# A change to a kernel

A Trainium2 kernel in Tile. Each change is traced through the code before it is run; then its result is given, and at the end why.

## The inputs

From the reference program:

~~~python
D_MODEL = 1024
BATCH = 1
SEQ = 1024
DEPTH = 1
DEC_BATCH = 8
DEC_SEQ = 1
PAST_LEN = 256
PAGE_SIZE = 128
N_HEADS = 16
HEAD_DIM = 64
KV_HEADS = 4
Q_PER_KV = N_HEADS // KV_HEADS
ATTN_SCALE = HEAD_DIM ** -0.5
IDX_HEADS = 8
IDX_DIM = 64
IDX_SCALE = IDX_DIM ** -0.5
IDX_W_SCALE = IDX_HEADS ** -0.5
TOPK_MAX = 256
QBLK = 128
D_SGU = D_MODEL
SGU_GROUPS = 8
SGU_CH = D_SGU // SGU_GROUPS
CHUNK = 128
D_FF = 4 * D_MODEL
PLE_DIM = 256
EPS = 1e-6
IN_SPLITS = (N_HEADS * HEAD_DIM, KV_HEADS * HEAD_DIM, KV_HEADS * HEAD_DIM,
             IDX_HEADS * IDX_DIM, IDX_DIM, IDX_HEADS, D_SGU, D_SGU, D_MODEL, D_MODEL)
IN_WIDTH = sum(IN_SPLITS)
kernel_name = "dsa_gmlp_gated_hybrid_step"
_first_inputs = setup_inputs
_narrow_inputs = setup_inputs
~~~

The reference program's inputs, by name, type and shape:

~~~text
x_prompt: float32 [1, 1024, 1024]
x_sample: float32 [8, 1, 1024]
cache_k: float32 [1, 20, 128, 4, 64]
cache_v: float32 [1, 20, 128, 4, 64]
cache_kidx: float32 [1, 20, 128, 64]
page_table: int32 [8, 2]
p_prompt: float32 [1, 1, 1024, 256]
p_sample: float32 [1, 8, 1, 256]
g_mix: float32 [1, 1024]
w_in: float32 [1, 1024, 6216]
g_q: float32 [1, 64]
g_k: float32 [1, 64]
g_sgu: float32 [1, 1024]
w_s: float32 [1, 8, 128, 128]
b_s: float32 [1, 8, 128]
w_o: float32 [1, 1024, 1024]
g_ffn: float32 [1, 1024]
w_up: float32 [1, 1024, 4096]
w_down: float32 [1, 4096, 1024]
g_ple: float32 [1, 1024]
w_pg: float32 [1, 1024, 1024]
w_p: float32 [1, 256, 1024]
~~~

## The kernel

This version passes the check below. Parts that the changes do not touch are left out, as marked.

~~~python
from contextlib import ExitStack
import concourse.bass as bass
import concourse.tile as tile
from concourse import mybir
from concourse._compat import with_exitstack
from concourse.masks import make_identity
F32 = mybir.dt.float32
F32R = mybir.dt.float32r
I32 = mybir.dt.int32
AF = mybir.ActivationFunctionType
ALU = mybir.AluOpType
PSUM = bass.MemoryType.PSUM
DRAM = bass.MemoryType.DRAM
P = 128
D = 1024
S = 1024
NB = 8
T = S + NB
G = T // 3
KC = D // P
NT = S // P
HQ = 16
HKV = 4
HD = 64
HI = 8
PAST = 256
NPG = 2
LD = PAST + 1
TOPK = 256
TOPK_D = 64
FFB = 8
TH = T // 2
TQ = T // 4
DOWN = [FFB - 1] + list(range(FFB - 1))
EPS = 1e-6
NG, FILL = 2, 3.0
LAT, LAT2, SLACK, S_FIRST, T_LAST = 180.0, 60.0, 0.0, 1.5, 0.1
NSLOT = 37
AHEAD = {"q": -800.0, "k": -800.0, "v": -800.0, "ga": -800.0, "vb": -800.0, "u": -1500.0}
GROUP_NS = 3530.0
TAKEN = -3.2e38
FUTURE = -3.0e38
BETWEEN = -3.1e38
HIDE = -1e30
GROUPS = [(0, G), (G, 2 * G), (2 * G, 3 * G)]
LATE = [(TOPK, TOPK + (T - TOPK) // 2), (TOPK + (T - TOPK) // 2, T)]
class Counted:
    def __init__(self, eng, count):
        self._eng, self._count = eng, count
    def __getattr__(self, name):
        fn = getattr(self._eng, name)
        def call(*args, **kw):
            self._count(name, args, kw)
            return fn(*args, **kw)
        return call
@with_exitstack
def step_kernel(ctx, tc, xT, pT, w_in, w_o, w_up, w_down, w_pg, w_p, gv, gqk, wsT, b_s,
                cache_k, cache_v, cache_ki, pages, yT, kT, kiT, v_nat, vn_nat, vnsT):
    nc = tc.nc
    act, pool, sp = nc.scalar, nc.gpsimd, nc.sync
    clock = {"pe": 0.0, "dve": 0.0, "pump": False}
    def columns(ap):
        n = 1
        for d in ap.shape[1:]:
            n *= d
        return n
    def count_pe(name, args, kw):
        if name == "transpose":
            clock["pe"] += 108.0
        else:
            n = columns(args[2])
            clock["pe"] += n / 2.4 + 3.0 if args[2].dtype == F32R else max(n / 0.6, 215.0)
    def count_dve(name, args, kw):
        out = kw.get("in_values") if name == "match_replace" else kw.get("in_") if name == "max" else None
        if out is None:
            out = kw["out"] if "out" in kw else args[0]
        if not clock["pump"]:
            clock["dve"] = max(clock["dve"], clock["pe"])
        clock["dve"] += 1.05 * columns(out) + 70.0
    pe, dve = Counted(nc.tensor, count_pe), Counted(nc.vector, count_dve)
    cst = ctx.enter_context(tc.tile_pool(name="cst", bufs=1))
    big = ctx.enter_context(tc.tile_pool(name="slots", bufs=1))
    sml = ctx.enter_context(tc.tile_pool(name="small", bufs=1))
    ps = ctx.enter_context(tc.tile_pool(name="ps", bufs=1, space=PSUM))
    drm = ctx.enter_context(tc.tile_pool(name="drm", bufs=1, space=DRAM))
    ctx.enter_context(tc.manual_schedule())
    def slot(name, shape=(P, T), dt=F32):
        return big.tile(list(shape), dt, name=name, tag="s", bufs=NSLOT)
    def part(name):
        return big.tile([P, G], F32, name=name, tag="part", bufs=3)
    def wide(name, dt=F32):
        return big.tile([P, KC, T], dt, name=name, tag="wide", bufs=1)
    def small(name, shape, dt=F32, bufs=1):
        return sml.tile(list(shape), dt, name=name, tag=name, bufs=bufs)
    def bank(name):
        return ps.tile([P, 512], F32, name=name, tag="mm", bufs=4)
    def bank2(name):
        return ps.tile([P, 1024], F32, name=name, tag="big", bufs=2)
# ... lines 99 to 101 left out
    def later(n, fn):
        deferred.append([n, fn])
    def pump(ahead):
        clock["pump"] = True
        while background and clock["dve"] < clock["pe"] + GROUP_NS + ahead:
            try:
                if next(background[0]) is None:
                    break
            except StopIteration:
                background.pop(0)
        clock["pump"] = False
    paced = []
    tiny = []
    def drip():
        if tiny:
            tiny.pop(0)()
    def tick(ahead=None):
        for gen in list(paced):
            if next(gen, None) is None:
                paced.remove(gen)
        due = []
# ... lines 123 to 126 left out
        for d in due:
            deferred.remove(d)
            d[1]()
        while tiny:
            drip()
        if ahead is not None:
            pump(ahead)
    def flush():
        while deferred or tiny:
            while tiny:
                drip()
            tick()
    plan = [(w_in[c], KC, pool if c > 1 else dve) for c in range(w_in.shape[0])]
    plan += [(w_o[c], KC, dve) for c in range(KC)]
    plan += [(w_up[4 * f + c], KC, dve) for f in range(FFB) for c in (0, 2, 1, 3)]
    at_pg = len(plan)
    plan += [(w_pg[c], KC, dve) for c in range(KC)]
    pauses = (w_in.shape[0], at_pg)
    raws, halves = {}, {}
    at = [0]
    def load_weight(n):
        if n < len(plan) and n not in raws:
            src, k, _ = plan[n]
            raws[n] = slot("wraw", [P, k, P])
            sp.dma_start(out=raws[n], in_=src)
    def split_weight(n):
        if n < len(plan) and n not in halves:
            load_weight(n)
            _, k, eng = plan[n]
            hi = slot("whi", [P, k, P], F32R)
            lo = slot("wlo", [P, k, P], F32R)
            act.copy(hi, raws[n])
            eng.tensor_tensor(out=lo, in0=raws[n], in1=hi.bitcast(F32), op=ALU.subtract)
            halves[n] = (hi, lo)
    def weight():
        n = at[0]
        at[0] += 1
        split_weight(n)
        if n + 1 not in pauses:
            split_weight(n + 1)
            if n + 2 not in pauses:
                load_weight(n + 2)
        return halves.pop(n)
    def dense(A, groups=GROUPS, W=None, base=0):
        hi, lo = W or weight()
        n = len(A[0])
        for a, b in groups:
            p = bank("acc")
            for k in range(n):
                for w, x in ((hi, A[0]), (hi, A[1]), (lo, A[0])):
                    mm(p[:, :b - a], w[:, base + k, :], x[k][:, a:b],
                       start=(k == 0 and w is hi and x is A[0]), stop=(k == n - 1 and w is lo))
            yield a, b, p[:, :b - a]
    def dense_in_step(A, jobs, hook=None, lag=0, ks=range(KC)):
        n = len(A[0])
        for step in range(n + lag * (len(jobs) - 1)):
            for j, ((hi, lo), groups, outs) in enumerate(jobs):
                at_ = step - lag * j
                if not 0 <= at_ < n:
                    continue
                k = ks[at_]
                for w, x in ((hi, A[0]), (hi, A[1]), (lo, A[0])):
                    for (a, b), p in zip(groups, outs):
                        mm(p[:, :b - a], w[:, k, :], x[k][:, a:b],
                           start=(at_ == 0 and w is hi and x is A[0]), stop=(at_ == n - 1 and w is lo))
            if hook:
                hook(step)
        return [[(a, b, p[:, :b - a]) for (a, b), p in zip(groups, outs)] for _, groups, outs in jobs]
    def split_scaled(src, hi, lo, g):
        act.activation(hi, src, AF.Copy, scale=g)
        dve.scalar_tensor_tensor(out=lo, in0=src, scalar=g, in1=hi.bitcast(F32),
                                 op0=ALU.mult, op1=ALU.subtract)
    QT = T - 3 * 2 * P
    def token_sums(sq, sel, then, make, wait):
        p = make("hst")
        for j in range(4):
            mm(p[32 * j:32 * j + 32, :QT], sel, sq[:, 2 * P * j:2 * P * j + QT], start=True, stop=True)
        st = part("hss")
        act.copy(st[:, :QT], p[:, :QT])
        def turn():
            t = make("hsp")
            for n in range(2):
                pe.transpose(t[:, n * P:(n + 1) * P], st[:, n * P:(n + 1) * P], ident)
            pe.transpose(t[:NB, 2 * P:3 * P], st[:, 2 * P:QT], ident)
            then(t[:, :2 * P].rearrange("p (s j c) -> p j s c", s=2, j=4), t[:NB, 2 * P + 96:3 * P])
        wait(1, turn)
    def by_pairs(a):
        return a.rearrange("p (j s) -> p j s", s=2)
    def inv_rms(sq, n, name, then, make=bank2, wait=later):
        r = small(name, [P, NT + 1])
        pool.memset(r, 1.0)
        def power(prompt, new):
            dve.tensor_scalar(by_pairs(r[:, :NT]), prompt[:, :, :, 0], 1.0 / n, EPS, op0=ALU.mult, op1=ALU.add)
            dve.tensor_scalar(r[:NB, NT:], new[:, 0:1], 1.0 / n, EPS, op0=ALU.mult, op1=ALU.add)
            pool.tensor_tensor(out=r, in0=r, in1=half[:, :NT + 1], op=ALU.pow)
            then(r)
        token_sums(sq, ones, power, make, wait)
    def along_tokens(r, name):
        R = slot(name)
        p = bank2("rb")
        for t in range(NT):
            pe.transpose(p[:, t * P:(t + 1) * P], r[:, t:t + 1].to_broadcast([P, P]), ident)
        q = bank2("rbd")
        pe.transpose(q[:, :NB], r[:NB, NT:NT + 1].to_broadcast([NB, P]), ident[:NB, :NB])
        act.copy(R[:, :S], p)
        act.copy(R[:, S:], q[:, :NB])
        return R
    def across(out, col):
        n = col.shape[0]
        mm(out, col.to_broadcast([n, 64]), ident[:n, :n], start=True, stop=True)
# ... lines 237 to 239 left out
    sp.dma_start(out=raws[0][:, :FIRST], in_=w_in[0][:, :FIRST])
    gvt = cst.tile([P, 4, KC], F32, name="gvt")
    act.dma_start(out=gvt, in_=gv)
    for a, b in GROUPS:
        sp.dma_start(out=x0s[0][:, a:b], in_=xT[0][:, a:b])
    sp.dma_start(out=x0s[1], in_=xT[1])
    sp.dma_start(out=raws[0][:, FIRST:], in_=w_in[0][:, FIRST:])
    for k in range(2, KC):
        if k == W1_AT:
            load_weight(1)
        sp.dma_start(out=x0s[k], in_=xT[k])
    load_weight(2)
    gqkt = cst.tile([P, 2], F32, name="gqkt")
    sp.dma_start(out=gqkt, in_=gqk)
    ident = cst.tile([P, P], F32, name="ident")
    make_identity(nc, ident)
    ones = cst.tile([P, 32], F32, name="ones")
    pool.memset(ones, 1.0)
    half = cst.tile([P, 18], F32, name="half")
    pool.memset(half, -0.5)
    pair = cst.tile([P, 32], F32, name="pair")
# ... lines 261 to 264 left out
    for _ in range(WARM):
        mm(warm[:, :P], ident, ident, start=True, stop=True)
    halves[0] = slot("whi", [P, KC, P], F32R), slot("wlo", [P, KC, P], F32R)
    def split_first(ks):
        hi, lo = halves[0]
        act.copy(hi[:, ks], raws[0][:, ks])
        dve.tensor_tensor(out=lo[:, ks], in0=raws[0][:, ks], in1=hi[:, ks].bitcast(F32), op=ALU.subtract)
    def square_input(k):
        if k % 2:
            act.activation(x0s[k], x0s[k], AF.Square)
        else:
            pool.tensor_tensor(out=x0s[k], in0=x0s[k], in1=x0s[k], op=ALU.mult)
# ... lines 277 to 295 left out
    X = (xh, xl)
    gq8 = cst.tile([P, 1], F32, name="gq8")
# ... lines 298 to 306 left out
    def split_heads(q, a, b, p, then=None):
        for h in range(2):
            o = 64 * h
            act.copy(q[h][o:o + 64, a:b], p[o:o + 64])
        if then:
            then()
        for h in range(2):
            o, x = 64 * h, 64 - 64 * h
            dve.tensor_tensor(out=q[h][x:x + 64, a:b], in0=p[o:o + 64], in1=q[h][o:o + 64, a:b].bitcast(F32),
                              op=ALU.subtract)
    def index_queries(c, a, b, p):
        split_heads(qis[2 * c:2 * c + 2], a, b, p)
        if b == T:
            dve.tensor_copy(dqi[:, c, :], p[:, b - a - NB:])
    def input_norm():
        inv_rms(accsq, D, "r_x", lambda r: (norm.update(r=r), later(1, input_norm_along)))
    def input_norm_along():
        norm["R"] = along_tokens(norm["r"], "R_x")
        norm["r2"], norm["r2w"] = small("r2", [P, NT + 1]), small("r2w", [P, NT + 1])
        dve.tensor_tensor(out=norm["r2"], in0=norm["r"], in1=norm["r"], op=ALU.mult)
        dve.tensor_scalar(norm["r2w"], norm["r2"], HI ** -0.5 * HD ** -0.5, None, op0=ALU.mult)
        later(1, index_keys)
        later(2, index_weights)
    def index_keys():
        dve.tensor_tensor(out=kis[0:64, :], in0=kraw[0:64, :], in1=norm["R"][0:64, :], op=ALU.mult)
        sp.dma_start(out=kiT, in_=kis[0:64, :])
        pool.tensor_copy(kid, kis[0:64, S:])
        kih, kil = slot("kih", dt=F32R), slot("kil", dt=F32R)
        key_split.extend([kih, kil])
        act.copy(kih[0:64, :], kis[0:64, :])
        act.copy(kih[64:128, :], kis[0:64, :])
        dve.tensor_tensor(out=kil[0:64, :], in0=kis[0:64, :], in1=kih[0:64, :].bitcast(F32), op=ALU.subtract)
        act.copy(kil[64:128, :], kil[0:64, :].bitcast(F32))
    def index_weights():
        r2w = norm["r2w"]
        p = bank2("wit")
        for t in range(NT):
            pe.transpose(p[:, t * 64:(t + 1) * 64], kraw[64:128, t * P:(t + 1) * P], ident[64:128, 64:128])
        pe.transpose(p[:NB, 512:576], kraw[64:128, S:T], ident[64:128, 64:128])
        dve.tensor_tensor(out=wi[:, :NT, :], in0=p[:, :512].rearrange("p (t c) -> p t c", c=64)[:, :, :HI],
                          in1=r2w[:, :NT].unsqueeze(2).to_broadcast([P, NT, HI]), op=ALU.mult)
        dve.tensor_tensor(out=wi[:NB, NT, :], in0=p[:NB, 512:512 + HI],
                          in1=r2w[:NB, NT:].to_broadcast([NB, HI]), op=ALU.mult)
    at[0] = 2
# ... lines 351 to 363 left out
    r, R, r2 = norm["r"], norm["R"], norm["r2"]
# ... lines 365 to 367 left out
    def mask_tile(i):
        L = (i + 1) * P
        if i not in (2, 4):
            return slot("mask", [P, L])
        if not packs:
            packs[0] = slot("mask", [P, 1024])
        return packs[0][:, :L] if i == 2 else packs[0][:, 1024 - L:]
    def score_tiles(tiles):
        behind = None
        n = 0
        for i in tiles:
            L = (i + 1) * P
# ... lines 380 to 390 left out
                def behind(m=m, rl=rl, h=h, i=i, L=L):
                    if h == 0:
                        dve.tensor_scalar(m, rl, wi[:, i, h:h + 1], None, op0=ALU.mult)
                    else:
                        dve.scalar_tensor_tensor(out=m, in0=rl, scalar=wi[:, i, h:h + 1], in1=m,
                                                 op0=ALU.mult, op1=ALU.add)
                    if h == HI - 1:
                        pool.affine_select(out=m[:, L - P:], in_=m[:, L - P:], pattern=[[-1, P]],
                                           compare_op=ALU.is_ge, fill=FUTURE, base=0, channel_multiplier=1)
                        scored.add(i)
# ... lines 401 to 406 left out
    def take_round(m, rows=P):
        m8 = small("m8", [P, 8], bufs=4)
        dve.max(out=m8[:rows], in_=m)
        return lambda: dve.match_replace(out=m, in_to_replace=m8[:rows], in_values=m, imm_value=TAKEN)
    steps_done = {}
    def left(tiles):
        return TOPK // 4 + 2 - steps_done.get(tiles, 0)
    def take_tiles(tiles):
        while not all(i in scored for i in tiles):
            yield None
        for _ in range(TOPK // 8):
# ... lines 418 to 431 left out
    msgu_d = drm.tile([P, NT, T], F32, name="msgu_d")
    sga_d = drm.tile([P, NT, T], F32, name="sga_d")
    q_d = drm.tile([2, P, KC, S], F32, name="q_d")
    ks_d = drm.tile([HKV // 2, 2, P, S], F32, name="ks_d")
    def head_scale(sq, f, then=None):
        def sums():
            pool.memset(f, 1.0)
            token_sums(sq, pair, factor, bank, later)
        def factor(prompt, new):
            dve.tensor_tensor(out=f[:, :NT].rearrange("p (j s) h -> p j s h", s=2), in0=prompt[:, :, :, :2],
                              in1=by_pairs(r2[:, :NT]).unsqueeze(3).to_broadcast([P, NT // 2, 2, 2]), op=ALU.mult)
            dve.tensor_tensor(out=f[:NB, NT], in0=new[:, :2], in1=r2[:NB, NT:].to_broadcast([NB, 2]), op=ALU.mult)
            dve.tensor_scalar(f, f, 1.0 / HD, EPS, op0=ALU.mult, op1=ALU.add)
            pool.tensor_tensor(out=f, in0=f, in1=half.rearrange("p (t h) -> p t h", h=2), op=ALU.pow)
        def scale():
            dve.tensor_tensor(out=f, in0=f, in1=r.unsqueeze(2).to_broadcast([P, NT + 1, 2]), op=ALU.mult)
            if then:
                then()
# ... lines 450 to 453 left out
    def square_heads(c, sq, a, b, p):
        act.activation(sq[:, a:b], p, AF.Square)
        if b == T:
            act.copy(dq[:, c, :], p[:, S - a:])
# ... lines 458 to 514 left out
        sp.dma_start(out=v_nat[:S, c * P:(c + 1) * P].rearrange("(n p) c -> p n c", p=P), in_=vt)
# ... lines 516 to 521 left out
    def project_values():
        for c in range(HKV // 2):
            vr = slot("vr")
            for a, b, p in dense(X):
                act.copy(vr[:, a:b], p)
                tick(AHEAD["v"])
            later(3, lambda c=c, vr=vr: value_block(c, vr))
    od = small("od", [P, KC, NB])
    def decode():
        pt = small("pt", [P, NB * NPG], I32)
        sp.dma_start(out=pt, in_=bass.AP(tensor=pages.tensor, offset=pages.offset, ap=[[0, P], [1, NB * NPG]]))
# ... lines 533 to 536 left out
        def page(out, cache, j):
            pool.indirect_dma_start(out=out, out_offset=None, in_=cache,
                                    in_offset=bass.IndirectOffsetOnAxis(ap=idx[:, j:j + 1], axis=0))
# ... lines 540 to 551 left out
        wd = drm.tile([NB, HI], F32, name="wd")
        sp.dma_start(out=wd, in_=wi[:NB, NT, :])
        wc = small("wc", [NB * HI, 1])
        sp.dma_start(out=wc, in_=wd.rearrange("b (h o) -> (b h) o", o=1))
# ... lines 556 to 622 left out
        def gather(b, cache):
            pgs[b] = t = slot("pg", [P, 4, HKV * HD])
            for j in range(4):
                page(t[:, j, :], cache, b * NPG + j)
# ... lines 627 to 697 left out
        for _ in range(4):
# ... lines 699 to 718 left out
        sp.dma_start(out=sga_d[:, g, :], in_=sg)
# ... lines 720 to 733 left out
    sp.dma_start(out=wst, in_=wsT)
# ... lines 735 to 737 left out
    sp.dma_start(out=bh, in_=bass.AP(tensor=b_s.tensor, offset=b_s.offset, ap=[[0, P], [1, NT * P]]))
    later(4, lambda: act.activation(bh, bh, AF.Copy, scale=0.5))
    w00 = small("w00", [P, NT])
    sp.dma_start(out=w00, in_=bass.AP(tensor=wsT.tensor, offset=wsT.offset, ap=[[0, P], [P, NT]]))
# ... lines 742 to 745 left out
    def value_norm():
        inv_rms(vacc, D, "r_v", lambda r: (rv.__setitem__(0, r), later(1, more)))
        def more():
            pd = bank2("rvd")
            pe.transpose(pd[:, :NB], rv[0][:NB, NT:].to_broadcast([NB, P]), ident[:NB, :NB])
            act.copy(rvd, pd[:, :NB])
            mix_in(0)
    mixed = {}
    def mix_in(g):
        vg = vba[:, g, :]
        p = bank2("vt")
        for n in range(NT):
            pe.transpose(p[:, n * P:(n + 1) * P], vg[:, n * P:(n + 1) * P], ident)
        vn = slot("vn", [P, NT, P])
        dve.tensor_tensor(out=vn, in0=p.rearrange("p (n c) -> p n c", c=P),
                          in1=rv[0][:, :NT].unsqueeze(2).to_broadcast([P, NT, P]), op=ALU.mult)
        sp.dma_start(out=vn_nat[:, g * P:(g + 1) * P].rearrange("(n p) c -> p n c", p=P), in_=vn)
        dve.tensor_tensor(out=vnd[:, g, :], in0=vg[:, S:], in1=rvd, op=ALU.mult)
        later((1, 4, 2)[(g > 0) + (g == NT - 1)], lambda: mix_out(g, vn))
    def mix_out(g, vn):
        p = bank2("mix")
        for n in range(NT):
            mm(p[:, n * P:(n + 1) * P], vn[:, n, :], wst[:, g, :], start=True, stop=True)
        mixed[g] = mx = slot("mx")
        dve.scalar_tensor_tensor(out=mx[:, :S].rearrange("p (n t) -> p n t", t=P),
                                 in0=p.rearrange("p (n t) -> p n t", t=P), scalar=0.5,
                                 in1=bh[:, g, :].unsqueeze(1).to_broadcast([P, NT, P]),
                                 op0=ALU.mult, op1=ALU.add)
        dve.tensor_scalar(mx[:, S:], vnd[:, g, :], w00[:, g:g + 1], bh[:, g, 0:1], op0=ALU.mult, op1=ALU.add)
    khd, kld = {}, {}
    def load_keys(c):
        o = (c % 2) * 64
        for n, d in enumerate((khd, kld)):
            d[c] = slot("kh", [P, S], F32R)
            for x in (0, 64):
                sp.dma_start(out=d[c].bitcast(F32)[x:x + 64], in_=ks_d[c // 2, n, o:o + 64])
    qsts = {}
    def load_queries(i):
        qsts[i] = [slot("qst", [P, KC, P], F32R) for _ in range(2)]
        for h in range(2):
            sp.dma_start(out=qsts[i][h].bitcast(F32), in_=q_d[h, :, :, i * P:(i + 1) * P])
    order = [7, 0, 4, 3, 5, 1, 6, 2]
    us = {}
    def sgu_u(g):
        us[g] = u = slot("u")
        for a, b, p in dense(X):
            dve.tensor_tensor(out=u[:, a:b], in0=p, in1=R[:, a:b], op=ALU.mult)
            act.activation(u[:, a:b], u[:, a:b], AF.Gelu_apprx_tanh)
            tick(AHEAD["u"])
    def sgu_gate(g, groups=GROUPS, W=None):
        u, mx = us.pop(g), mixed.pop(g)
        for a, b, p in dense(X, groups, W):
            sg = part("sg")
            dve.tensor_tensor(out=sg, in0=p, in1=R[:, a:b], op=ALU.mult)
            act.activation(sg, sg, AF.Tanh, scale=0.5)
            dve.scalar_tensor_tensor(out=mx[:, a:b], in0=sg, scalar=1.0, in1=mx[:, a:b],
                                     op0=ALU.add, op1=ALU.mult)
            tick(AHEAD["u"])
        if groups is GROUPS:
            later(2, lambda: gate_out(g, u, mx))
        return u, mx
    def gate_out(g, u, mx):
        pool.tensor_tensor(out=u, in0=u, in1=mx, op=ALU.mult)
        sp.dma_start(out=msgu_d[:, g, :], in_=u)
# ... lines 810 to 825 left out
    sp.dma_start(out=vnsT, in_=vnd)
# ... lines 827 to 836 left out
        def __init__(self, eng, ns, fn, deps=(), prio=0.0, lag=0.0):
            self.eng = (eng,) if isinstance(eng, str) else eng
            self.ns = ns if isinstance(ns, tuple) else (ns,)
            self.fn, self.prio, self.lag = fn, prio, lag
            self.deps = [d for d in deps if d is not None]
            self.end = None
            self.on = None
            ops.append(self)
        def start(self, n, free):
            t = free[self.eng[n]]
            for d in self.deps:
                t = max(t, d.end + d.lag + (LAT if d.on != self.eng[n] else 0.0 if d.on == "PE" else LAT2))
            return t
    def emit():
        free = dict.fromkeys(engines, 0.0)
        todo = list(ops)
        while todo:
# ... lines 854 to 864 left out
            o.fn(engines[o.on])
            todo.remove(o)
        return max(free.values())
    prev = None
    for a, b in GROUPS[NG:]:
        rest = {}
        def project(eng, k, a, b, rest):
            if k == 0:
                rest["p"] = bank("acc")
            hi, lo = W_last
            for w, x in ((hi, X[0]), (hi, X[1]), (lo, X[0])):
                mm(rest["p"][:, :b - a], w[:, k, :], x[k][:, a:b], start=(k == 0 and w is hi and x is X[0]),
                   stop=(k == KC - 1 and w is lo))
        def scaled(eng, a, b, rest):
            rest["sg"] = part("sg")
            eng.tensor_tensor(out=rest["sg"], in0=rest["p"][:, :b - a], in1=R[:, a:b], op=ALU.mult)
        def gate(eng, rest):
            eng.activation(rest["sg"], rest["sg"], AF.Tanh, scale=0.5)
        def times(eng, a, b, rest):
            eng.scalar_tensor_tensor(out=mx_last[:, a:b], in0=rest["sg"], scalar=1.0, in1=mx_last[:, a:b],
                                     op0=ALU.add, op1=ALU.mult)
        for k in range(KC):
            prev = Op("PE", 441.0, lambda e, k=k, a=a, b=b, rest=rest: project(e, k, a, b, rest), [prev], FILL)
        o = Op("DVE", 430.0, lambda e, a=a, b=b, rest=rest: scaled(e, a, b, rest), [prev], -9.0)
        o = Op("ACT", 380.0, lambda e, rest=rest: gate(e, rest), [o], -9.0)
# ... lines 890 to 896 left out
    for tiles in pairs:
        rounds = [i for i in tiles if i not in done]
        if rounds:
            gen = takers[tiles]
# ... lines 901 to 909 left out
    def query_ops(i, deps, prio):
        q_ops[i] = [Op("SP", 120.0, lambda e: load_queries(i), deps, prio, lag=3000.0 if deps else 6000.0)]
    def unit_ops(n, i, c):
        L = (i + 1) * P
# ... lines 914 to 920 left out
        def load(eng):
            env["ga"], env["ms"] = small("ga", [P, 2, P], bufs=3), small("ms", [P, 2, P], bufs=3)
            eng.dma_start(out=env["ga"], in_=sga_d[:, 2 * c:2 * c + 2, cols])
            eng.dma_start(out=env["ms"], in_=msgu_d[:, 2 * c:2 * c + 2, cols])
        ld = Op("SP", 120.0, load, [back3, gated_out if c == HKV - 1 else None], prio, lag=3000.0)
        def scores(eng, hs):
            room = bank2("sc")
            for n, h in enumerate(hs):
                p = env["sc", h] = room[:, 512 * n:] if n else room
                lhs = qsts[i][h % 2][:, 2 * c + h // 2, :]
                for a in range(0, L, 512):
                    b = min(L, a + 512)
                    mm(p[:, a:b], lhs, khd[c][:, a:b], start=True, stop=False)
                    mm(p[:, a:b], lhs, kld[c][:, a:b], start=False, stop=True)
        def masked(eng, h):
            if h == 0:
                env["mx"], env["sum"] = small("mx4", [P, 8], bufs=4), small("sm4", [P, 4], bufs=4)
            if h % per == 0:
                env["room"] = slot("p", [P, per, L])
            s = env["room"][:, h % per, :]
            env["p"].append(s)
            eng.tensor_tensor_reduce(out=s, in0=env["sc", h][:, :L], in1=mask[i], scale=1.0, scalar=FUTURE,
                                     op0=ALU.add, op1=ALU.max, accum_out=env["mx"][:, h:h + 1])
        def bias(eng, h):
            sc = s_q[:, 2 * c + h // 2, i, h % 2:h % 2 + 1]
            eng.scalar_tensor_tensor(out=env["mx"][:, 4 + h:5 + h], in0=env["mx"][:, h:h + 1], scalar=-1.0, in1=sc,
                                     op0=ALU.mult, op1=ALU.mult)
        def exponential(eng, h):
            s = env["p"][h]
            sc = s_q[:, 2 * c + h // 2, i, h % 2:h % 2 + 1]
            eng.activation(s, s, AF.Exp, bias=env["mx"][:, 4 + h:5 + h], scale=sc, accum_out=env["sum"][:, h:h + 1])
        exps = []
        some = 2 if L <= 512 else 1
# ... lines 954 to 964 left out
        def inverse(eng):
            rc = small("rc4", [P, 4], bufs=2)
            eng.reciprocal(rc, env["sum"])
            env["rx"] = small("rx", [P, 4, 64], bufs=1)
            eng.tensor_copy(env["rx"], rc.unsqueeze(2).to_broadcast([P, 4, 64]))
        iv = Op("DVE", 430.0, inverse, exps + [back2], prio + 0.2)
        def along(eng):
            env["po"] = bank("po")
            for a in range(2):
                eng.transpose(env["po"][:, 256 + a * P:256 + (a + 1) * P],
                              env["rx"][:, 2 * a:2 * a + 2].rearrange("p a b -> p (a b)"), ident)
        def gated(eng):
            env["g2"] = small("g2", [P, 2, P], bufs=2)
            eng.tensor_tensor(out=env["g2"], in0=env["po"][:, 256:].rearrange("p (a t) -> p a t", a=2),
                              in1=env["ga"], op=ALU.mult)
        al = Op("PE", 220.0, along, [iv, back2], prio + 0.2)
        gt = Op("DVE", 340.0, gated, [al, ld], prio + 0.2)
        def turn(eng, j):
            env["pp", j] = pp = bank("pp")
            for h in range(4):
                eng.transpose(pp[:, h * P:(h + 1) * P], env["p"][h][:, j * P:(j + 1) * P], ident)
        def keep(eng, j):
            env["pt", j] = pt = big.tile([P, 2, 2, P], F32, name="pt", tag="pt", bufs=3)
            src = env["pp", j].rearrange("p (a b t) -> p a b t", a=2, b=2)
            if eng is act:
                eng.copy(pt, src)
            else:
                eng.tensor_copy(pt, src)
        def values(eng, j):
            pt = env["pt", j]
            for h in range(2):
                mm(env["po"][h * 64:(h + 1) * 64, :256], vts[c // 2][:, j, (c % 2) * HD:(c % 2 + 1) * HD],
                   pt[:, :, h, :], start=(j == 0), stop=(j == i))
# ... lines 998 to 1007 left out
        def merge(eng):
            eng.tensor_tensor(out=env["g2"], in0=env["po"][:, :256].rearrange("p (a t) -> p a t", a=2),
                              in1=env["g2"], op=ALU.mult)
        def add(eng):
            eng.tensor_tensor(out=m[:, 2 * c:2 * c + 2, cols], in0=env["g2"], in1=env["ms"], op=ALU.add)
        mg = Op("DVE", 340.0, merge, [pv_ops[-1]], prio - 0.5)
        ends.append(Op("Pool", 700.0, add, [mg], prio))
    for n, (i, c) in enumerate(units):
        if i not in q_ops:
            query_ops(i, [lasts[n - 4]] if n >= 4 else [], n - 8.0)
        unit_ops(n, i, c)
    def new_rows(eng):
        ga, ms = small("gad", [P, KC, NB]), small("msd", [P, KC, NB])
        sp.dma_start(out=ga, in_=sga_d[:, :, S:])
        sp.dma_start(out=ms, in_=msgu_d[:, :, S:])
        eng.tensor_tensor(out=od, in0=od, in1=ga, op=ALU.mult)
        eng.tensor_tensor(out=m[:, :, S:], in0=od, in1=ms, op=ALU.add)
    new = Op("Pool", 500.0, new_rows, [lasts[2], gated_out], 2.0)
    Op("SP", 60.0, lambda e: load_weight(at[0]), [lasts[-8]], 0.0)
    mh, ml = [None] * KC, [None] * KC
    def m_hi(eng, k):
        mh[k] = slot("mh", dt=F32R)
        eng.copy(mh[k], m[:, k, :])
    def m_lo(eng, k):
        ml[k] = slot("ml", dt=F32R)
        eng.tensor_tensor(out=ml[k], in0=m[:, k, :], in1=mh[k].bitcast(F32), op=ALU.subtract)
    sw = Op("ACT", 950.0, lambda e: split_weight(at[0]), [lasts[-5]], len(units) - 5.0, lag=1000.0)
    for k in range(KC):
        done_ = [e for e, (i, c) in zip(ends, units) if c == k // 2] + [new]
        hi = Op("ACT", 960.0, lambda e, k=k: m_hi(e, k), done_ + [sw], len(units) - 4.0 + k // 2 + 1.5)
        Op("DVE", 1150.0, lambda e, k=k: m_lo(e, k), [hi], len(units) - 4.0 + k // 2 + 1.5)
    emit()
    x1_d = drm.tile([P, KC, T], F32, name="x1_d")
# ... lines 1041 to 1043 left out
    for k in range(KC):
        sp.dma_start(out=x1[k], in_=xT[k])
    def in_step(A, hook=None, W=None, ks=range(KC)):
        return dense_in_step(A, [(W or weight(), GROUPS, [bank("acc") for _ in GROUPS])], hook, ks=ks)[0]
    class Norm:
        def __init__(self, gi, name, x):
            self.gi, self.name, self.x = gi, name, x
            self.hi, self.lo = [None] * KC, [None] * KC
            self.acc = slot("acc")
            self.n = 0
        def square(self, k):
            self.n += 1
            if self.n == 1:
                act.activation(self.acc, self.x[k], AF.Square)
            else:
                sq = slot("sq")
                act.activation(sq, self.x[k], AF.Square)
                eng = dve if self.n == KC else pool
                eng.tensor_tensor(out=self.acc, in0=self.acc, in1=sq, op=ALU.add)
        def split(self, k):
            self.hi[k], self.lo[k] = slot("nh", dt=F32R), slot("nl", dt=F32R)
            split_scaled(self.x[k], self.hi[k], self.lo[k], gvt[:, self.gi, k:k + 1])
        def keep(self, r):
            self.r = r
        def hook(self, k):
            if k == 3:
                inv_rms(self.acc, D, "r_" + self.name, self.keep, wait=lambda n, fn: setattr(self, "turn", fn))
            if k == 4:
                self.turn()
            if k == KC - 1:
                self.R = along_tokens(self.r, "R_" + self.name)
    M = (mh, ml)
    n1 = Norm(2, "1", x1)
    for k in range(KC):
        for a, b, p in (dense(M) if k else in_step(M, W=W0)):
            dve.tensor_tensor(out=x1[k][:, a:b], in0=p, in1=x1[k][:, a:b], op=ALU.add)
        sp.dma_start(out=x1_d[:, k, :], in_=x1[k])
        if k < 6:
            n1.square(k)
            n1.split(k)
    for k in (6, 7):
        n1.split(k)
        n1.square(k)
    X1 = (n1.hi, n1.lo)
    h_d = drm.tile([FFB - 1, 7, 2, P, 2, TH], F32, name="h_d")
    e_d = drm.tile([P, KC, T], F32, name="e_d")
    hw = wide("hw")
    own_ops = {}
    pieces = []
    def operands(f, j, row):
        b11, b12 = hw[:, row, :TH], hw[:, row, TH:]
        b21, b22 = hw[:, row + 1, :TH], hw[:, row + 1, TH:]
        t1, t2 = hw[:, row + 2, :TH], hw[:, row + 2, TH:]
        t3, t4 = hw[:, row + 3, :TH], hw[:, row + 3, TH:]
        def less(out, x, y):
            return lambda: dve.tensor_tensor(out=out, in0=x, in1=y, op=ALU.subtract)
        def keep(i, src):
            def piece():
                op = slot("hop", [P, 2, TH], F32R)
                act.copy(op[:, 0], src)
                dve.tensor_tensor(out=op[:, 1], in0=src, in1=op[:, 0].bitcast(F32), op=ALU.subtract)
                if f == DOWN[0]:
                    own_ops[i, j] = op
                else:
                    sp.dma_start(out=h_d[f, i, :, :, j, :].rearrange("h p t -> p h t"), in_=op.bitcast(F32))
            return piece
        return [keep(0, b11), less(t1, b12, b11), keep(1, t1), keep(2, b21), keep(3, b22), less(t3, b22, b12),
                keep(4, t3), less(t2, b22, t1), keep(5, t2), less(t4, b21, t2), keep(6, t4)]
    for f in range(FFB):
        for j in range(2):
            row = 4 * j
            for q, c in enumerate((j, j + 2)):
                h = hw[:, row + q, :]
                for a, b, p in (dense(X1) if f + j + q else in_step(X1, n1.hook)):
                    z = part("z")
                    act.activation(z, p, AF.Relu)
                    pool.tensor_tensor(out=h[:, a:b], in0=z, in1=z, op=ALU.mult)
                    for _ in range(2):
                        if pieces:
                            pieces.pop(0)()
            while pieces:
                pieces.pop(0)()
            pieces = operands(f, j, row)
    R2 = n1.R
    pool.tensor_tensor(out=R2, in0=R2, in1=R2, op=ALU.mult)
    def embed(g, between=None):
        ph, pl = [], []
        for k in range(2):
            e = slot("pe")
            sp.dma_start(out=e, in_=pT[k])
            h, l = slot("ph", dt=F32R), slot("pl", dt=F32R)
            act.copy(h, e)
            dve.tensor_tensor(out=l, in0=e, in1=h.bitcast(F32), op=ALU.subtract)
            ph.append(h)
            pl.append(l)
        raw = slot("pwraw", [P, 4, 2, P])
        hi, lo = slot("pwhi", [P, 4, 2, P], F32R), slot("pwlo", [P, 4, 2, P], F32R)
        sp.dma_start(out=raw, in_=w_p[4 * g:4 * g + 4].rearrange("c p k m -> p c k m"))
        act.copy(hi, raw)
        dve.tensor_tensor(out=lo, in0=raw, in1=hi.bitcast(F32), op=ALU.subtract)
        def project():
            for n in range(4):
                e = slot("e")
                for a, b, p in dense((ph, pl), W=(hi[:, n], lo[:, n])):
                    act.activation(e[:, a:b], p, AF.Copy, scale=0.5)
                sp.dma_start(out=e_d[:, 4 * g + n, :], in_=e)
        return project
    steps = [(f, o) for f in DOWN for o in range(4)]
    draw, dhalf, ds = {}, {}, {}
    def down_load(n):
        if n < len(steps):
            f, o = steps[n]
            draw[n] = slot("draw", [P, 4, 2, P])
            sp.dma_start(out=draw[n], in_=w_down[f, o])
    def down_sums(n):
        if n < len(steps):
            w = draw[n]
            a11, a12, a22, a21 = (w[:, q] for q in range(4))
            ds[n] = s_ = slot("ds", [P, 4, 2, P])
            pool.tensor_tensor(out=s_[:, 0], in0=a21, in1=a22, op=ALU.add)
            pool.tensor_tensor(out=s_[:, 1], in0=s_[:, 0], in1=a11, op=ALU.subtract)
            pool.tensor_tensor(out=s_[:, 2], in0=a11, in1=a21, op=ALU.subtract)
            pool.tensor_tensor(out=s_[:, 3], in0=a12, in1=s_[:, 1], op=ALU.subtract)
    def down_hi(n, part_):
        if n < len(steps):
            src = ds[n] if part_ else draw[n][:, :3]
            k = 4 if part_ else 3
            hi = slot("dhi", [P, k, 2, P], F32R)
            act.copy(hi, src)
            dhalf[n, part_] = [hi, None]
    def down_lo(n, part_):
        if n < len(steps):
            src = ds.pop(n) if part_ else draw[n][:, :3]
            k = 4 if part_ else 3
            hi = dhalf[n, part_][0]
            lo = slot("dlo", [P, k, 2, P], F32R)
            dve.tensor_tensor(out=lo, in0=src, in1=hi.bitcast(F32), op=ALU.subtract)
            dhalf[n, part_][1] = lo
    ops = {DOWN[0]: own_ops}
    def load_op(f, i):
        if f is None:
            return
        hl = [slot("hop", [P, 2, TH], F32R) for _ in range(2)]
        for h in range(2):
            sp.dma_start(out=hl[h].bitcast(F32), in_=h_d[f, i, h])
        d = ops.setdefault(f, {})
        for j in range(2):
            d[i, j] = (hl[0][:, j], hl[1][:, j])
    def right(f, i, j):
        op = ops[f][i, j]
        return op if isinstance(op, tuple) else (op[:, 0], op[:, 1])
    class Pair:
        def __init__(self, name, one):
            self.one = one
            if one:
                t = bank2(name)
                self.at = [t[:, 512 * s:512 * s + TQ] for s in range(2)]
                self.all = t.rearrange("p (s c) -> p s c", s=2)[:, :, :TQ]
            else:
                self.at = [bank(name)[:, :TQ] for _ in range(2)]
        def to(self, out, first):
            views = [(out.rearrange("p (s c) -> p s c", s=2), self.all)] if self.one else \
                [(out[:, TQ * s:TQ * s + TQ], self.at[s]) for s in range(2)]
            for o, p in views:
                if first:
                    act.copy(o, p)
                else:
                    dve.tensor_tensor(out=o, in0=p, in1=o, op=ALU.add)
    def product(n, f, i, w, pair, start):
        hi, lo = dhalf[n, w[0]]
        hi, lo = hi[:, w[1]], lo[:, w[1]]
        for j in range(2):
            xh, xl = right(f, i, j)
            for l, x in ((hi, xh), (hi, xl), (lo, xh)):
                for s in range(2):
                    mm(pair.at[s], l[:, j, :], x[:, TQ * s:TQ * s + TQ],
                       start=(start and j == 0 and l is hi and x is xh),
                       stop=(j == 1 and l is lo), skip_group_check=not start)
    A11, A12, A22 = (0, 0), (0, 1), (0, 2)
    S1, S2, S3, S4 = (1, 0), (1, 1), (1, 2), (1, 3)
    down_load(0)
    down_load(1)
    first_embed = embed(0)
    down_sums(0)
    for part_ in range(2):
        down_hi(0, part_)
        down_lo(0, part_)
    first_embed()
    while pieces:
        pieces.pop(0)()
    acc = wide("acc")
    u2s = [slot("u2", [P, 2, TH]) for _ in range(2)]
    n2 = None
    for n, (f, o) in enumerate(steps):
        down_load(n + 2)
        first, last = f == DOWN[0], f == DOWN[-1]
        follows = None if last else DOWN[DOWN.index(f) + 1]
        c11, d12 = acc[:, 2 * o, :TH], acc[:, 2 * o, TH:]
        c21, c22 = acc[:, 2 * o + 1, :TH], acc[:, 2 * o + 1, TH:]
        u2 = u2s[o // 2][:, o % 2]
        if o == 1:
            for i in range(2):
                load_op(follows, i)
        if last and o == 0:
            n2 = Norm(3, "2", [acc[:, 2 * (k % 4) + k // 4, :] for k in range(KC)])
        if last:
            xr = [slot("xr") for _ in range(2)]
            for h in range(2):
                sp.dma_start(out=xr[h], in_=x1_d[:, o + 4 * h, :])
        def free(i):
            if o == 3 and i > 1:
                load_op(follows, i)
        a = Pair("pa", True)
        product(n, f, 0, A11, a, True)
        a.to(u2, first)
        d = Pair("pd", True)
        product(n, f, 1, S1, d, True)
        d.to(c22, first)
        down_sums(n + 1)
        down_hi(n + 1, 0)
        product(n, f, 2, A12, a, False)
        a.to(c11, first)
        free(2)
        product(n, f, 3, S4, d, False)
        d.to(d12, first)
        free(3)
        down_lo(n + 1, 0)
        down_hi(n + 1, 1)
        c = Pair("pc", False)
        product(n, f, 4, S3, c, True)
        c.to(c22, False)
        free(4)
        b = Pair("pb", False)
        product(n, f, 5, S2, b, True)
        b.to(u2, False)
        free(5)
        down_lo(n + 1, 1)
        product(n, f, 6, A22, c, False)
        c.to(c21, first)
        free(6)
        dhalf.pop((n, 0))
        dhalf.pop((n, 1))
        draw.pop(n)
        if o == 3:
            ops.pop(f)
        if last:
            dve.tensor_tensor(out=d12, in0=d12, in1=u2, op=ALU.add)
            both = acc[:, 2 * o + 1, :].rearrange("p (s c) -> p s c", s=2)
            dve.tensor_tensor(out=both, in0=both, in1=u2.unsqueeze(1).to_broadcast([P, 2, TH]), op=ALU.add)
            for h in range(2):
                k = o + 4 * h
                x = n2.x[k]
                dve.tensor_tensor(out=x, in0=x, in1=R2, op=ALU.mult)
                (pool if o < 3 else dve).tensor_tensor(out=x, in0=x, in1=xr[h], op=ALU.add)
                n2.square(k)
            for k in ((), (0, 4), (1, 5), ())[o]:
                n2.split(k)
    last_embed = embed(1)
    load_weight(at_pg)
    load_weight(at_pg + 1)
    for k in (2, 6, 3, 7):
        n2.split(k)
    split_weight(at_pg)
    last_embed()
    X2 = (n2.hi, n2.lo)
    x2 = n2.x
    for k in range(KC):
        e = slot("e")
        sp.dma_start(out=e, in_=e_d[:, k, :])
        z = slot("y")
        for a, b, p in (dense(X2) if k else in_step(X2, n2.hook, ks=[0, 4, 1, 5, 2, 6, 3, 7])):
            dve.tensor_tensor(out=z[:, a:b], in0=p, in1=n2.R[:, a:b], op=ALU.mult)
            act.activation(z[:, a:b], z[:, a:b], AF.Tanh, scale=0.5)
            dve.scalar_tensor_tensor(out=z[:, a:b], in0=z[:, a:b], scalar=1.0, in1=e[:, a:b],
                                     op0=ALU.add, op1=ALU.mult)
            eng = dve if k == KC - 1 else pool
            eng.tensor_tensor(out=z[:, a:b], in0=z[:, a:b], in1=x2[k][:, a:b], op=ALU.add)
            if k == KC - 1:
                sp.dma_start(out=yT[k][:, a:b], in_=z[:, a:b])
        if k < KC - 1:
            sp.dma_start(out=yT[k], in_=z)
def kernel(x_prompt, x_sample, cache_k, cache_v, cache_kidx, page_table, p_prompt, p_sample, g_mix, w_in,
           g_q, g_k, g_sgu, w_s, b_s, w_o, g_ffn, w_up, w_down, g_ple, w_pg, w_p):
    import numpy as np
    import concourse.bacc as bacc
    from concourse.bass_utils import run_bass_kernel_spmd
    def lay(a):
        return np.ascontiguousarray(np.asarray(a))
    def chunks(w):
        k, m = w.shape
        return lay(w.reshape(k // P, P, m // P, P).transpose(2, 1, 0, 3))
    def feature_major(a, b):
        a = np.concatenate([np.asarray(a).reshape(S, -1), np.asarray(b).reshape(NB, -1)], 0)
        return lay(a.T.reshape(-1, P, T))
# ... lines 1338 to 1344 left out
    w_in_t = chunks(np.concatenate([first, wqi, wq, wk, wv, wga, wvb] + ugb, 1))
    wd = np.asarray(w_down)[0].reshape(FFB, 2, 2, P, 2, 4, P).transpose(0, 5, 3, 4, 1, 2, 6)
    wd = np.stack([wd[:, :, :, a, b] for a, b in ((0, 0), (0, 1), (1, 1), (1, 0))], 3)
    gvec = np.stack([np.asarray(g)[0].reshape(KC, P) for g in (g_mix, g_sgu, g_ffn, g_ple)], 0)
    ins = {
# ... lines 1350 to 1358 left out
        "gqk": lay(np.stack([np.tile(np.asarray(g)[0], 2) for g in (g_q, g_k)], 1)),
# ... lines 1360 to 1371 left out
    args = {n: nc.dram_tensor(n, a.shape, mybir.dt.from_np(a.dtype), kind="ExternalInput").ap()
            for n, a in ins.items()}
    args.update({n: nc.dram_tensor(n, s, F32, kind="ExternalOutput").ap() for n, s in outs.items()})
# ... lines 1375 to 1377 left out
    def token_major(a):
        return np.asarray(a).reshape(-1, T).T
# ... lines 1380 to 1389 left out
~~~

## The check

Each version is built for the chip and then run in the instruction-level simulator with its race detector on. The run must end, and the outputs must be finite and agree with the reference within bounds. A version can fail by a data race, a semaphore race, a deadlock, NaN or inf, wrong values, a read of memory that it has not written, or a refusal by the build. The simulator fills memory that was never written with NaN and refuses most reads of bytes that still belong to an earlier tile. Tile gives a tile its slot at its first write; tiles of one tag take their slots in the order in which the code first writes them, while other ready work may be reordered; a deadlock over slots is found when the kernel is built. The race detector takes semaphore waits and drains, with what follows from them, as order. Queue order serves between TensorE's matmuls and transposes, except in the row-tile case below; on another engine it does not order a compute instruction's write after an earlier compute instruction's read, whatever the distance. It also counts as data races, when nothing orders them, two engines on one PSUM bank and 32-partition quadrant, reads included; two matmuls from different row tiles of one tiling mode into one bank and quadrant; and two Pool instructions in which different Q7 cores both read or both write the same 16 partitions, the cores being counted from each operand's start partition. A wait on an engine's compute instruction covers its earlier compute instructions. Most reads of SBUF or PSUM bytes last written under another tensor's name are refused, padding included.

## Change 1, to the kernel above

~~~diff
--- before.py
+++ after.py
@@ -32,6 +32,7 @@
 TH = T // 2
 TQ = T // 4
 DOWN = [FFB - 1] + list(range(FFB - 1))
+X1_AT = 12
 EPS = 1e-6
 NG, FILL = 2, 3.0
 LAT, LAT2, SLACK, S_FIRST, T_LAST = 180.0, 60.0, 0.0, 1.5, 0.1
@@ -1109,24 +1110,7 @@
             return piece
         return [keep(0, b11), less(t1, b12, b11), keep(1, t1), keep(2, b21), keep(3, b22), less(t3, b22, b12),
                 keep(4, t3), less(t2, b22, t1), keep(5, t2), less(t4, b21, t2), keep(6, t4)]
-    for f in range(FFB):
-        for j in range(2):
-            row = 4 * j
-            for q, c in enumerate((j, j + 2)):
-                h = hw[:, row + q, :]
-                for a, b, p in (dense(X1) if f + j + q else in_step(X1, n1.hook)):
-                    z = part("z")
-                    act.activation(z, p, AF.Relu)
-                    pool.tensor_tensor(out=h[:, a:b], in0=z, in1=z, op=ALU.mult)
-                    for _ in range(2):
-                        if pieces:
-                            pieces.pop(0)()
-            while pieces:
-                pieces.pop(0)()
-            pieces = operands(f, j, row)
-    R2 = n1.R
-    pool.tensor_tensor(out=R2, in0=R2, in1=R2, op=ALU.mult)
-    def embed(g, between=None):
+    def embed(g):
         ph, pl = [], []
         for k in range(2):
             e = slot("pe")
@@ -1141,13 +1125,13 @@
         sp.dma_start(out=raw, in_=w_p[4 * g:4 * g + 4].rearrange("c p k m -> p c k m"))
         act.copy(hi, raw)
         dve.tensor_tensor(out=lo, in0=raw, in1=hi.bitcast(F32), op=ALU.subtract)
-        def project():
-            for n in range(4):
-                e = slot("e")
-                for a, b, p in dense((ph, pl), W=(hi[:, n], lo[:, n])):
-                    act.activation(e[:, a:b], p, AF.Copy, scale=0.5)
-                sp.dma_start(out=e_d[:, 4 * g + n, :], in_=e)
-        return project
+        def project(n):
+            e = slot("e")
+            for a, b, p in dense((ph, pl), W=(hi[:, n], lo[:, n])):
+                act.activation(e[:, a:b], p, AF.Copy, scale=0.5)
+                yield
+            sp.dma_start(out=e_d[:, 4 * g + n, :], in_=e)
+        return [project(n) for n in range(4)]
     steps = [(f, o) for f in DOWN for o in range(4)]
     draw, dhalf, ds = {}, {}, {}
     def down_load(n):
@@ -1179,6 +1163,27 @@
             lo = slot("dlo", [P, k, 2, P], F32R)
             dve.tensor_tensor(out=lo, in0=src, in1=hi.bitcast(F32), op=ALU.subtract)
             dhalf[n, part_][1] = lo
+    for f in range(FFB):
+        for j in range(2):
+            row = 4 * j
+            for q, c in enumerate((j, j + 2)):
+                h = hw[:, row + q, :]
+                for a, b, p in (dense(X1) if f + j + q else in_step(X1, n1.hook)):
+                    z = part("z")
+                    dve.tensor_tensor(out=z, in0=p, in1=n1.R[:, a:b], op=ALU.mult)
+                    act.activation(z, z, AF.Relu)
+                    pool.tensor_tensor(out=h[:, a:b], in0=z, in1=z, op=ALU.mult)
+                    for _ in range(2):
+                        if pieces:
+                            pieces.pop(0)()
+                if f == FFB - 1 and j and not q:
+                    first_embed = embed(0)
+                    down_load(0)
+                    down_load(1)
+                    down_sums(0)
+            while pieces:
+                pieces.pop(0)()
+            pieces = operands(f, j, row)
     ops = {DOWN[0]: own_ops}
     def load_op(f, i):
         if f is None:
@@ -1221,14 +1226,14 @@
                        stop=(j == 1 and l is lo), skip_group_check=not start)
     A11, A12, A22 = (0, 0), (0, 1), (0, 2)
     S1, S2, S3, S4 = (1, 0), (1, 1), (1, 2), (1, 3)
-    down_load(0)
-    down_load(1)
-    first_embed = embed(0)
-    down_sums(0)
-    for part_ in range(2):
-        down_hi(0, part_)
-        down_lo(0, part_)
-    first_embed()
+    for n in range(2):
+        pieces.pop(0)()
+    halving = [lambda i=i, part_=part_: i(0, part_) for part_ in range(2) for i in (down_hi, down_lo)]
+    for block in first_embed:
+        for _ in block:
+            for todo in (halving, pieces):
+                if todo:
+                    todo.pop(0)()
     while pieces:
         pieces.pop(0)()
     acc = wide("acc")
@@ -1246,13 +1251,16 @@
                 load_op(follows, i)
         if last and o == 0:
             n2 = Norm(3, "2", [acc[:, 2 * (k % 4) + k // 4, :] for k in range(KC)])
-        if last:
-            xr = [slot("xr") for _ in range(2)]
-            for h in range(2):
-                sp.dma_start(out=xr[h], in_=x1_d[:, o + 4 * h, :])
+        add_x1 = n - X1_AT if 0 <= n - X1_AT < KC else None
+        if add_x1 is not None:
+            xr = slot("xr")
+            r = (add_x1 + 4) % KC
+            sp.dma_start(out=xr, in_=x1_d[:, r // 2 + 4 * (r % 2), :])
         def free(i):
             if o == 3 and i > 1:
                 load_op(follows, i)
+        if last and o:
+            n2.split(o - 1)
         a = Pair("pa", True)
         product(n, f, 0, A11, a, True)
         a.to(u2, first)
@@ -1267,6 +1275,8 @@
         product(n, f, 3, S4, d, False)
         d.to(d12, first)
         free(3)
+        if last and o:
+            n2.split(o + 3)
         down_lo(n + 1, 0)
         down_hi(n + 1, 1)
         c = Pair("pc", False)
@@ -1284,27 +1294,28 @@
         dhalf.pop((n, 0))
         dhalf.pop((n, 1))
         draw.pop(n)
+        if add_x1 is not None:
+            pool.tensor_tensor(out=acc[:, r, :], in0=acc[:, r, :], in1=xr, op=ALU.add)
         if o == 3:
             ops.pop(f)
         if last:
             dve.tensor_tensor(out=d12, in0=d12, in1=u2, op=ALU.add)
             both = acc[:, 2 * o + 1, :].rearrange("p (s c) -> p s c", s=2)
             dve.tensor_tensor(out=both, in0=both, in1=u2.unsqueeze(1).to_broadcast([P, 2, TH]), op=ALU.add)
-            for h in range(2):
-                k = o + 4 * h
-                x = n2.x[k]
-                dve.tensor_tensor(out=x, in0=x, in1=R2, op=ALU.mult)
-                (pool if o < 3 else dve).tensor_tensor(out=x, in0=x, in1=xr[h], op=ALU.add)
+            if o == 0:
+                last_embed = embed(1)
+            if o == 1:
+                load_weight(at_pg)
+                load_weight(at_pg + 1)
+            for k in (o, o + 4):
                 n2.square(k)
-            for k in ((), (0, 4), (1, 5), ())[o]:
-                n2.split(k)
-    last_embed = embed(1)
-    load_weight(at_pg)
-    load_weight(at_pg + 1)
-    for k in (2, 6, 3, 7):
+            for block in [last_embed.pop(0) for _ in range((0, 1, 1, 2)[o])]:
+                for _ in block:
+                    pass
+            if o == 2:
+                split_weight(at_pg)
+    for k in (3, 7):
         n2.split(k)
-    split_weight(at_pg)
-    last_embed()
     X2 = (n2.hi, n2.lo)
     x2 = n2.x
     for k in range(KC):
~~~

### Trace

1. The hunks, in order.
- `X1_AT = 12`: a step index.
- The up loop moves below the down helpers. `R2` goes, and `z` becomes `p*n1.R` on DVE, then Relu on ACT. Tags of `z` and its operands: `part`, `mm`, and `s` for `n1.R`.
- `embed` now returns four generators. It uses slots `pe/ph/pl/pwraw/pwhi/pwlo/e` and the DRAM tile `e_d`.
- At f=7, j=1, q=0: `embed(0)`, `down_load(0)`, `down_load(1)`, `down_sums(0)`.
- After the loop, halving and `pieces` are interleaved with the embed blocks.
- `xr`: one slot in steps 12..19, added by Pool into `acc[:, r, :]`.
- Last f: `n2.split(o - 1)` at the start and `n2.split(o + 3)` in the middle of the step. `embed(1)` runs after o=0, two weight loads after o=1, `split_weight(at_pg)` after o=2, and the blocks are spread over o=1..3.

2. Is `n1.R` written before its first read? For f=j=q=0 the iterable is `in_step(X1, n1.hook)`. It runs all eight hook calls, with `self.R = along_tokens(...)` at k=7, before the body runs. Three `mm` banks are held meanwhile, and the hook uses `bank2` of tag `big`. The read is covered.

3. Is the arithmetic unchanged? R is an inverse rms, so it is positive, and relu(pR)^2 = R^2 relu(p)^2. The Strassen sums combine column halves (`b12 - b11`), so scaling before them is exact algebra. Scaling before the products replaces the old multiply by R2 after them. DVE takes one PSUM input `p` and one SBUF input, which is legal.

4. Is `x1` added to the right row, once, after the `first` copy? Row r holds k = r//2 + 4*(r%2), the inverse of `acc[:, 2 * (k % 4) + k // 4, :]`.
- n=12 gives r=4, n=15 gives r=7, n=16 gives r=0, n=19 gives r=3: eight rows, once each.
- The copies with `first` are steps 0..3.
- No row of `acc` feeds another row; only `u2` does, and it gets no x1.
- The Pool add has SBUF operands only, and Tile orders it against the DVE adds on the same tile. This closes.

5. Generators: `project(n)` binds n as its parameter, and the DMA after the last `yield` runs when the `for` exhausts it. Twelve yields serve four halvings and nine remaining pieces (11 - 2 = 9). Halving order is hi0, lo0, hi1, lo1, so `dhalf[0, *]` is complete before `product(0, ...)`.

6. Slots of tag "s" (NSLOT = 37) at the end of the up phase, counting tiles that later code still reads.
- At f=7, j=1, after q=0: X1 16, R 1, last weight pair 2. No pg weight is loaded, since `at_pg` is in `pauses`.
- Six of 11 pieces have run, giving 4 `hop`.
- `embed(0)` keeps ph, pl twice and pwhi, pwlo: 6. `draw` 2, `ds` 1. The sum is 32.
- During q=1 three more `hop` make 35, under 37. After it X1, R and the weights are released.

7. Middle steps, such as n=13: current operands 14, next operands 0 and 1 hold 4, `u2s` 2, `draw` 2, `dhalf` up to 8, `ds` 1, `xr` 1. That is 32 at most, so it fits.

8. Last f, o=0 (n=28). At its end the live tiles are 14 operands (`load_op`, two per i for seven i, all read until o=3), `u2s` 2, `dhalf[29]` 4 and `draw[30]` 1, which is 21. `embed(1)` adds 6 and `n2.acc` adds 1, giving 28.

9. o=1 (n=29).
- `down_load(31)` 29, `n2.split(0)` 31, `ds[30]` 32, `dhi` 33, `n2.split(4)` 35, `dlo` 36.
- `draw[30]` then leaves: 35. `down_hi(30, 1)`: 36. Product 5 releases the part-1 pair: 34.
- `down_lo(30, 1)` takes one and `ds` goes: 34. Product 6 releases two: 32. `u2s[0]` goes after the `both` add: 31.
- `load_weight(at_pg)` and `load_weight(at_pg + 1)`: 33. `sq` and `e` each reach 34 for a moment.
- Itemised at the end: operands 14, `u2s[1]` 1, `dhalf[30]` 4, `draw[31]` 1, embed 6, acc 1, nh/nl 4, pg raws 2. The sum is 33.

10. o=2 (n=30).
- `down_load(32)` does nothing, as `len(steps)` is 32.
- `n2.split(1)` takes two: 35. `down_sums(31)`: 36. `down_hi(31, 0)`: 37.
- After product 3 comes `if last and o: n2.split(o + 3)`, which is `n2.split(5)`, needing tiles 38 and 39.
- Has anything been released meanwhile? `dhalf[30, 1]` is read by products 4 and 5, and `dhalf[30, 0]` by product 6, all later in the code. `draw[31]` is read by `down_lo(31, 0)`, later. `ds[31]` is read by `down_hi(31, 1)` and `down_lo(31, 1)`, later. Embed operands serve blocks 1, 2 and 3. The pg raws wait for `split_weight`. The 14 operands are needed in step 31. Nothing has been released.

11. Could a later release serve? Product 5 depends on none of the waiting tiles, so if it were moved ahead it would free two slots for nh and nl of k=5.
- The next first write is `dlo` in `down_lo(31, 0)`, again at 37 live. Its slot can only come from product 6.
- Product 6 accumulates into pair c after `c.to(c22, False)` has read it on DVE, and that add stands behind `down_lo(31, 0)` in DVE's written order.
- In that order the `dlo` write waits for product 6, product 6 waits for the DVE add, and the add waits behind the `dlo` write: a cycle.
- The kernel enters `tc.manual_schedule()`, which points to the written order. The printed lines do not say whether the builder would move the add forward.

12. The pressure does not end there. After o=2 the live set is operands 14, `u2s` 1, `dhalf[31]` 4, nh/nl 8, acc 1, pg raws 2, embed 6: 36. `split_weight(at_pg)` needs whi (37) and wlo (38) while its raw is still read, so this place overruns too, before any product of step 31 is written.

13. Check on the count: in the version before, `embed(1)` and the pg loads came after step 31. At o=2 it held 14+1+4+1 plus acc 1, R2 1, nh/nl 4 and xr 2, which is 28, rising to about 32. The earlier loads bring eight tiles forward, and splits 1 and 5 move into the step, which is what passes 37.

14. Remaining places: the splits cover k = 0,4,1,5,2,6,3,7, each after its row is final. `square` runs eight times, the last on DVE. The final loop reads `n2.R` and `e_d` after they are written. No fault there.

15. Weighing: values, rows and operand legality close. The slot demand at `n2.split(5)` in step 30 exceeds 37 by two, with every release written later, and a DVE-order cycle follows. The forecast is a slot deadlock found at build. The remaining doubt is whether the builder would reorder enough work to escape it.

Verdict before the run: it deadlocks (chance of passing: 13 in 100).

### Result

The version deadlocked.

~~~text
DeadlockException: Deadlock detected!
Tile dlo_17655 (needed by I-17656, InstTensorTensor from kernel.py::55) is waiting for a slot of tag 's' of pool 'slots' (bufs=37); all of that tag's slots are held by acc_17287, dhi_17464, dhi_17623, dlo_17496, draw_17425, ds_17618, hop_16914, hop_16915, hop_16918, hop_16919, hop_17200, hop_17201, hop_17217, hop_17218, hop_17241, hop_17242, hop_17261, hop_17262, hop_17281, hop_17282, nh_17427, nh_17492, nh_17586, nh_17651, nl_17428, nl_17493, nl_17587, nl_17652, ph_17405, ph_17411, pl_17406, pl_17412, pwhi_17416, pwlo_17417, u2_13844, wraw_17550, wraw_17552.
If the tiles on a line above must be live at the same time, raise bufs= for their tag or give some of them another tag.
  line 1386, in kernel: with tile.TileContext(nc) as tc:
~~~

## Trying a fix

Steps 10 to 12 found it. `dlo_17655` is `down_lo(31, 0)` in step 30. All 37 slots are held, including `nh_17651`, `nl_17652` from `n2.split(5)`, raws `wraw_17550`, `wraw_17552`, and `dhi_17464`, `dlo_17496` awaiting product 6. Split 5 and the pg work must follow releases.

~~~diff
--- before.py
+++ after.py
@@ -1276,6 +1276,7 @@
         d.to(d12, first)
         free(3)
-        if last and o:
-            n2.split(o + 3)
+        if last and o == 3:
+            load_weight(at_pg)
+            load_weight(at_pg + 1)
         down_lo(n + 1, 0)
         down_hi(n + 1, 1)
@@ -1292,4 +1293,6 @@
         c.to(c21, first)
         free(6)
+        if last and o:
+            n2.split(o + 3)
         dhalf.pop((n, 0))
         dhalf.pop((n, 1))
@@ -1305,7 +1308,4 @@
             if o == 0:
                 last_embed = embed(1)
-            if o == 1:
-                load_weight(at_pg)
-                load_weight(at_pg + 1)
             for k in (o, o + 4):
                 n2.square(k)
@@ -1313,5 +1313,5 @@
                 for _ in block:
                     pass
-            if o == 2:
+            if o == 3:
                 split_weight(at_pg)
     for k in (3, 7):
~~~

Step 30 starts at 31 live slots, peaks at 36 in `down_hi(31, 1)`, and ends at 34 after split 5. Step 31 reaches 36 with `n2.split(2)`; four products then release eight operands before the two raws arrive, and `split_weight(at_pg)` comes after all fourteen are gone. The splits still read finished rows. The margin of one slot and a fault hidden in the unbuilt tail remain the risks, though the counts favour a pass. Chance of passing: 85 in 100.

The patched version passed the check.

The run confirms that the counts fit; the patched version was not run on a chip. The patch cures the fault and mends the `split_weight(at_pg)` of step 12. It gives up the mid-step split and the pg loads after o=1. No run tested a hunk alone. "Split 5 and the pg work must follow releases" is too strong: delaying the six `embed(1)` tiles alone lowers the step 30 written peak from 40 to 34.

## Why change 1 failed

A first write needs a free slot of its tag, and a slot is free only when every instruction that writes or reads its last tile is done. The limit is `NSLOT = 37`, the stop is the builder's. Before the change `embed(1)` and the pg loads stood after step 31, and the splits of k=1 and 5 at the end of step 30, behind its products, which kept these lines under the limit.

On a chip. The build stops while the instructions are being ordered, so no program exists and nothing reaches a chip.

The trace in hindsight. The forecast was right. Steps 10 and 11 decided it, and they hold: the written order overruns, product 5 can go ahead, and the next `dlo` has product 6 as its source of a slot. Whether the builder would move the DVE add forward was left open in step 11; the result settles that nothing rescued this build. Step 12's second overrun, 36 plus two, was never reached; the patched version lacks it, because `split_weight(at_pg)` now runs at the end of step 31, when the 14 operands have been released.

To carry over. When loads and splits are moved earlier into a loop that shares one slot tag, add up the live tiles at each new first write, then ask whether the instruction that would free the next slot depends on an engine's work written behind the waiting write.
